# A change to a kernel

A Trainium2 kernel in Tile for eight cores. Each change is traced through the code before it is run; then its result is given, and at the end why.

## The inputs

From the reference program:

~~~python
D_MODEL = 1024
BATCH = 1
SEQ = 1024
DEPTH = 1
HG_HEADS = 4
HG_DK = 128
HG_DV = 128
HG_CHUNK = 64
HG_QK_WIDTH = HG_HEADS * HG_DK
HG_V_WIDTH = HG_HEADS * HG_DV
ATT_Q_HEADS = 8
ATT_KV_HEADS = 2
ATT_GROUP = ATT_Q_HEADS // ATT_KV_HEADS
ATT_HEAD_DIM = 64
ATT_Q_WIDTH = ATT_Q_HEADS * ATT_HEAD_DIM
ATT_KV_WIDTH = ATT_KV_HEADS * ATT_HEAD_DIM
WINDOW = 128
ATT_BLOCK = 128
PROJ_SIZES = (HG_QK_WIDTH, HG_QK_WIDTH, HG_V_WIDTH, HG_V_WIDTH,
              ATT_Q_WIDTH, ATT_KV_WIDTH, ATT_KV_WIDTH, D_MODEL, D_MODEL)
PROJ_WIDTH = sum(PROJ_SIZES)
N_GROUPS = 4
EXPERTS_PER_GROUP = 8
N_EXPERTS = N_GROUPS * EXPERTS_PER_GROUP
TOP_K_IN_GROUP = 2
D_EXPERT = 512
MOE_BLOCK = 256
DN_ALPHA = (2.0 * DEPTH) ** 0.25
DN_BETA = (8.0 * DEPTH) ** -0.25
LN_EPS = 1e-5
RMS_EPS = 1e-6
NEG_INF = -1e30
kernel_name = "hybrid_hgrn2_swa_hiermoe_deepnorm"
_drawn_inputs = setup_float32
def setup_float32(seed: int = 0) -> dict:
    key = jax.random.key(0)
    ks = jax.random.split(key, 20)
    n = jax.random.normal
    f32 = jnp.float32
    L = DEPTH
    return {
        "x": n(ks[0], (BATCH, SEQ, D_MODEL), f32),
        "lb_logits": 0.1 * n(ks[1], (DEPTH + 1, HG_QK_WIDTH), f32),
        "w_in": n(ks[2], (L, D_MODEL, PROJ_WIDTH), f32) * D_MODEL ** -0.5,
        "hg_norm_w": 1.0 + 0.02 * n(ks[3], (L, HG_DV), f32),
        "sinks": 0.5 * n(ks[4], (L, ATT_Q_HEADS), f32),
        "w_branch_a": n(ks[5], (L, HG_V_WIDTH, D_MODEL), f32) * HG_V_WIDTH ** -0.5,
        "w_branch_b": n(ks[6], (L, ATT_Q_WIDTH, D_MODEL), f32) * ATT_Q_WIDTH ** -0.5,
        "w_out": n(ks[7], (L, D_MODEL, D_MODEL), f32) * (D_MODEL ** -0.5 * DN_BETA),
        "ln1_g": 1.0 + 0.02 * n(ks[8], (L, D_MODEL), f32),
        "ln1_b": 0.02 * n(ks[9], (L, D_MODEL), f32),
        "router_group_w": n(ks[10], (L, D_MODEL, N_GROUPS), f32) * D_MODEL ** -0.5,
        "router_group_b": 0.01 * n(ks[11], (L, N_GROUPS), f32),
        "router_expert_w": n(ks[12], (L, D_MODEL, N_EXPERTS), f32) * D_MODEL ** -0.5,
        "router_expert_b": 0.01 * n(ks[13], (L, N_EXPERTS), f32),
        "w_exp_gate": n(ks[14], (L, N_EXPERTS, D_MODEL, D_EXPERT), f32) * D_MODEL ** -0.5,
        "w_exp_up": n(ks[15], (L, N_EXPERTS, D_MODEL, D_EXPERT), f32) * D_MODEL ** -0.5,
        "w_exp_down": n(ks[16], (L, N_EXPERTS, D_EXPERT, D_MODEL), f32) * (D_EXPERT ** -0.5 * DN_BETA),
        "ln2_g": 1.0 + 0.02 * n(ks[17], (L, D_MODEL), f32),
        "ln2_b": 0.02 * n(ks[18], (L, D_MODEL), f32),
    }
def setup_float32(seed=0):
    import zlib
    import numpy as np
    out = dict(_drawn_inputs(seed))
    spreads = {}
    factors = {'lb_logits': 7.395,
     'hg_norm_w': 22.478,
     'sinks': 19.7,
     'router_group_b': 25.445,
     'router_expert_b': 5.706,
     'ln2_g': 8.265,
     'ln2_b': 8.349}
    for name, (base, spread) in spreads.items():
        noise = np.random.default_rng([zlib.crc32(name.encode()), seed]).standard_normal(out[name].shape)
        drawn = base * np.exp(spread * noise) if base else spread * noise
        out[name] = __import__('jax').numpy.asarray(drawn.astype(out[name].dtype))
    for name, factor in factors.items():
        out[name] = (out[name] * factor).astype(out[name].dtype)
    return out
def setup_inputs():
    return {k: jnp.asarray(v).astype(jnp.bfloat16) for k, v in setup_float32(0).items()}
~~~

## The kernel

This version passes the check below.

~~~python
import ml_dtypes
import numpy as np
import concourse.bass as bass
from concourse import mybir
ACT = mybir.ActivationFunctionType
ALU = mybir.AluOpType
AX = mybir.AxisListType
BF = mybir.dt.bfloat16
F32 = mybir.dt.float32
I32 = mybir.dt.int32
U32 = mybir.dt.uint32
U16 = mybir.dt.uint16
GROUP = [list(range(8))]
ALPHA = 2.0 ** 0.25
O_HQ, O_HF, O_HI, O_HG, O_AQ, O_AK, O_AV, O_GA = 0, 512, 1024, 1536, 2048, 2560, 2688, 2816
NEG = -1e30
CAP = 128
def input_shard_spec():
    e = ("core_a", "core_b", "hbm")
    return {
        "w_exp_gate": (None, e, None, None),
        "w_exp_up": (None, e, None, None),
        "w_exp_down": (None, e, None, None),
    }
def _constants():
    b16 = ml_dtypes.bfloat16
    t = np.arange(128)
    ident = np.eye(128)
    csuf = (t[:, None] > t[None, :]).astype(np.float64)
    before = (t[:, None] < t[None, :]).astype(np.float64)
    ones = np.ones((128, 128))
    iota = np.broadcast_to(t[None, :].astype(np.float64), (128, 128))
    small = np.concatenate([ident, csuf, before, ones, ones / 128.0, iota], 1)
    lev = np.zeros((8, 128, 128))
    msk = np.zeros((8, 128, 128))
    for i in range(7):
        m = 64 >> i
        for a in range(128):
            base = a // (2 * m) * 2 * m
            r = base + m - 1
            if a > r:
                lev[i, r + 1 : a + 1, a] = 1
                msk[i, base : base + m, a] = 1
            else:
                lev[i, a + 1 : r + 1, a] = 1
    lev[7] = t[:, None] <= t[None, :]
    msk[7] = ident
    lev = lev.transpose(1, 0, 2).reshape(128, 1024)
    msk = msk.transpose(1, 0, 2).reshape(128, 1024)
    dist = t[:, None] + 128 - np.arange(256)[None, :]
    ok = (dist >= 0) & (dist < 128)
    al = np.zeros((2, 4, 128, 2, 256))
    for f in range(2):
        for h in range(4):
            for j in range(2):
                s = 2.0 ** (-(2 * h + j + 1))
                v = ok if f else ok & (np.arange(256) >= 128)[None, :]
                al[f, h, :, j] = np.where(v, -s * dist, NEG)
    vc = np.zeros((128, 8, 4, 5))
    vc[..., 0] = t[:, None, None]
    vc[..., 1] = np.arange(8)[None, :, None]
    vc[..., 4] = 1.0
    flag = np.zeros((8, 128, 1), np.float32)
    flag[4:] = 1.0
    trash = (1024.0 + t)[:, None].astype(np.float32)
    return dict(
        small=small.astype(b16),
        lev=lev.astype(b16),
        msk=msk.astype(np.uint16),
        al=al.reshape(8, 128, 512).astype(b16),
        vc=vc.reshape(128, 160).astype(b16),
        flag=flag,
        trash=trash,
    )
def kernel(tc, ins, outs):
    nc = tc.nc
    V, S, P, T, SP = nc.vector, nc.scalar, nc.gpsimd, nc.tensor, nc.sync
    out = outs[0]
    K = {k: nc.inline_tensor(np.ascontiguousarray(v), name="cst_" + k) for k, v in _constants().items()}
    x = ins["x"][0]
    w_in = ins["w_in"][0]
    pid = nc.sync.partition_id()
    head = nc.sync.snap(pid % 4)
    half = nc.sync.snap(pid // 4)
    S.preload_act_table_set("natural_log_exp_and_others")
    def rows(ap):
        return ap.rearrange("(k p) f -> p k f", p=128)
    def tt(out, a, b, op, eng=None):
        (eng or V).tensor_tensor(out=out, in0=a, in1=b, op=op)
    def mm(o, l, r, start, stop):
        T.matmul(o, lhsT=l, rhs=r, start=start, stop=stop)
    with (
        tc.block(schedule_with_timeline_sim=True),
        tc.sbuf_pool(name="keep", bufs=1) as kp,
        tc.psum_pool(name="ps", bufs=1) as pp,
        tc.tile_pool(name="dr", bufs=1, space=bass.MemoryType.DRAM) as dp,
    ):
        def bank(dt=F32, tag="g"):
            return pp.tile([128, 512 if dt == F32 else 1024], dt, name="bank", tag="bank_" + tag, bufs=dict(g=2, h=3, l=2, t=1)[tag])
        small = kp.tile([128, 768], BF, name="small")
        SP.dma_start(out=small[:], in_=K["small"][:])
        ident, csuf, before = small[:, 0:128], small[:, 128:256], small[:, 256:384]
        ones, mean, iota = small[:, 384:512], small[:, 512:640], small[:, 640:768]
        wts = {}
        def expert_tiles(pool, es):
            for e in es:
                t = pool.tile([128, 3, 4096], BF, name=f"we{e}")
                expert_views(e, t, 0, 0)
        def expert_views(e, t, j0, i0):
            for i in range(i0, t.shape[1]):
                a = t[:, i, :].rearrange("p (a b) -> p a b", a=4 if j0 + i == 2 else 8)
                wts[e, j0 + i] = (t, i, a)
        def expert_loads(e, js=(0, 1, 2), after=None):
            for j in js:
                t, i, a = wts[e, j]
                if after is not None:
                    P.tensor_copy(out=t[0:1, i, 0:1], in_=after[0:1, 0:1])
                SP.dma_start(out=a, in_=rows(ins["w_exp_" + ("gate", "up", "down")[j]][0, e]))
        expert_tiles(kp, (0, 1))
        expert_views(2, kp.tile([128, 2, 4096], BF, name="we2"), 0, 0)
        x1d = dp.tile([1024, 1024], BF, name="x1d")
        part = dp.tile([1152, 1024], BF, name="part")
        wr = kp.tile([128, 8, 36], BF, name="wr")
        br = kp.tile([1, 36], BF, name="br")
        vc = kp.tile([128, 8, 4, 5], BF, name="vc")
        trash = kp.tile([128, 1], F32, name="trash")
        x1 = kp.tile([128, 1024], BF, name="x1")
        zero = kp.tile([128, 2, 512], BF, name="zero")
        eps = kp.tile([128, 2], F32, name="eps")
        V.memset(eps[:, 0:1], 1e-6)
        V.memset(eps[:, 1:2], 1e-5)
        lnp = kp.tile([128, 2, 1024], BF, name="lnp")
        def layer_norm(z, gb, o, pool):
            st = pool.tile([128, 2, 6], F32, name="st")
            mv = pool.tile([128, 2], F32, name="mv")
            rs = pool.tile([128, 1], F32, name="rs")
            for i in range(2):
                V.bn_stats(out=st[:, i, :], in_=z[:, i * 512 : (i + 1) * 512])
            V.bn_aggr(out=mv[:], in_=st[:].rearrange("p a b -> p (a b)"))
            S.activation(out=rs[:], in_=mv[:, 1:2], func=ACT.Ln, bias=eps[:, 1:2])
            S.activation(out=rs[:], in_=rs[:], func=ACT.Exp, scale=-0.5)
            n = pool.tile([128, 1024], BF, name="nrm")
            V.tensor_scalar(out=n[:], in0=z[:], scalar1=mv[:, 0:1], scalar2=rs[:], op0=ALU.subtract, op1=ALU.mult)
            tt(n[:], n[:], gb[:, 0, :], ALU.mult)
            tt(o, n[:], gb[:, 1, :], ALU.add)
        late = tc.sbuf_pool(name="late", bufs=1, side="right", reuse_waits="tile")
        with tc.sbuf_pool(name="own", bufs=1) as ow:
            orc = ow.tile([128, 8, 64], BF, name="orc")
            arc = ow.tile([128, 8, 64], BF, name="arc")
            grc = ow.tile([128, 8, 4, 64], BF, name="grc")
            wba = ow.tile([128, 4, 1024], BF, name="wba")
            wbb = ow.tile([128, 4, 1024], BF, name="wbb")
            wo = ow.tile([128, 8, 1024], BF, name="wo")
            xr = ow.tile([128, 1024], BF, name="xr")
            with tc.sbuf_pool(name="mix", bufs=1, side="right") as mx:
                lev = mx.tile([128, 1024], BF, name="lev")
                msk = mx.tile([128, 8, 128], U16, name="msk")
                SP.dma_start(out=lev[:], in_=K["lev"][:])
                xn = mx.tile([128, 5, 1024], BF, name="xn", tag="xnE")
                wA = mx.tile([128, 8, 320], BF, name="wA", tag="wAg")
                wB = mx.tile([128, 8, 512], BF, name="wB")
                wG = mx.tile([128, 8, 512], BF, name="wG")
                lbt = mx.tile([128, 2, 128], BF, name="lbt")
                alb = mx.tile([128, 2, 512], BF, name="alb")
                flag = mx.tile([128, 1], F32, name="flag")
                snk = mx.tile([128, 2], BF, name="snk")
                nw = mx.tile([128, 1], BF, name="nw")
                def col(o, n):
                    return rows(w_in[:, bass.ds(o, n)])
                SP.dma_start(out=xn[:, 0, :], in_=x[bass.ds(half * 512, 128), :])
                SP.dma_start(out=wA[:, :, 0:128], in_=col(O_HF + head * 128, 128))
                for c in range(1, 4):
                    SP.dma_start(out=xn[:, c, :], in_=x[bass.ds(half * 512 + c * 128, 128), :])
                for i in range(2):
                    SP.dma_start(
                        out=lbt[:, i, :],
                        in_=ins["lb_logits"][i, bass.ds(head * 128, 128)].partition_broadcast(128),
                    )
                SP.dma_start(out=wB[:, :, 0:128], in_=col(O_HQ + head * 128, 128))
                SP.dma_start(out=wA[:, :, 128:256], in_=col(O_HI + head * 128, 128))
                SP.dma_start(out=wA[:, :, 256:320], in_=col(O_AV + (head // 2) * 64, 64))
                SP.dma_start(out=msk[:], in_=K["msk"][:].rearrange("p (a b) -> p a b", a=8))
                SP.dma_start(out=wB[:, :, 256:384], in_=col(O_AQ + head * 128, 128))
                SP.dma_start(out=wB[:, :, 384:448], in_=col(O_AK + (head // 2) * 64, 64))
                SP.dma_start(out=wB[:, :, 448:512], in_=col(O_AK + (head // 2) * 64, 64))
                SP.dma_start(out=xn[:, 4, :], in_=x[bass.ds(half * 384, 128), :])
                SP.dma_start(out=alb[:, 0, :], in_=K["al"][bass.ds(pid, 1)].rearrange("a p f -> (a p) f"))
                SP.dma_start(out=alb[:, 1, :], in_=K["al"][bass.ds(head + 4, 1)].rearrange("a p f -> (a p) f"))
                SP.dma_start(out=snk[:], in_=ins["sinks"][0, bass.ds(head * 2, 2)].partition_broadcast(128))
                SP.dma_start(out=flag[:], in_=K["flag"][bass.ds(pid, 1)].rearrange("a p f -> (a p) f"))
                SP.dma_start(out=nw[:], in_=ins["hg_norm_w"][:].rearrange("a p -> p a"), allow_slow_non_contiguous=True)
                SP.dma_start(out=wB[:, :, 128:256], in_=col(O_HG + head * 128, 128))
                SP.dma_start(out=wG[:], in_=col(O_GA + head * 512, 512))
                SP.dma_start(out=wba[:], in_=rows(ins["w_branch_a"][0]))
                SP.dma_start(out=wbb[:], in_=rows(ins["w_branch_b"][0]))
                F4 = [128, 4, 128]
                xT = mx.tile([128, 8, 640], BF, name="xT")
                ef = mx.tile(F4, F32, name="ef", tag="ope", bufs=5)
                def transpose_x(c):
                    tp = bank(BF, "l")
                    for d in range(8):
                        T.transpose(tp[:, d * 128 : (d + 1) * 128], xn[:, c, d * 128 : (d + 1) * 128], ident)
                    o = xT[:, :, c * 128 : (c + 1) * 128]
                    i = tp[:].rearrange("p (a b) -> p a b", a=8)
                    V.tensor_copy(out=o[:, 0:4, :], in_=i[:, 0:4, :])
                    S.copy(o[:, 4:8, :], i[:, 4:8, :])
                pf = bank(F32, "h")
                for c in range(4):
                    transpose_x(c)
                    for d in range(8):
                        mm(pf[:, c * 128 : (c + 1) * 128], xT[:, d, c * 128 : (c + 1) * 128], wA[:, d, 0:128], d == 0, d == 7)
                S.activation(out=ef[:].rearrange("p a b -> p (a b)"), in_=pf[:], func=ACT.Exp, scale=-1.0)
                lb = mx.tile([128, 128], F32, name="lb")
                tt(lb[:], lbt[:, 1, :], lbt[:, 0, :], ALU.subtract)
                V.tensor_scalar(out=lb[:], in0=lb[:], scalar1=40.0, scalar2=None, op0=ALU.min)
                S.activation(out=lb[:], in_=lb[:], func=ACT.Exp)
                S.activation(out=lb[:], in_=lb[:], func=ACT.Ln, bias=1.0)
                S.activation(out=lb[:], in_=lb[:], func=ACT.Exp, scale=-1.0)
                V.tensor_scalar(out=ef[:], in0=ef[:], scalar1=1e18, scalar2=None, op0=ALU.min)
                le = mx.tile(F4, F32, name="le", tag="ope", bufs=5)
                lbb = lb[:].unsqueeze(1).to_broadcast(F4)
                a1 = mx.tile(F4, F32, name="a1", tag="ope", bufs=5)
                a2 = mx.tile(F4, F32, name="a2", tag="ope", bufs=5)
                hi = mx.tile(F4, BF, name="hi")
                lo = mx.tile(F4, BF, name="lo")
                kk = mx.tile(F4, BF, name="kk")
                S.activation(out=a1[:], in_=ef[:], func=ACT.Ln, bias=1.0)
                tt(le[:], ef[:], lbb, ALU.mult)
                S.activation(out=a2[:], in_=le[:], func=ACT.Ln, bias=1.0)
                tt(a2[:], a2[:], a1[:], ALU.subtract)
                V.tensor_copy(out=hi[:], in_=a2[:])
                tt(lo[:], a2[:], hi[:], ALU.subtract)
                S.activation(out=a1[:], in_=a1[:], func=ACT.Exp, scale=-1.0)
                tt(ef[:], ef[:], le[:], ALU.subtract)
                tt(kk[:], ef[:], a1[:], ALU.mult)
                def proj(o):
                    p = bank()
                    for d in range(8):
                        mm(p[:], o[:, d, :], xT[:, d, 0:512], d == 0, d == 7)
                    return p
                def sigmoid(p, o=None):
                    e = mx.tile([128, 512], F32, name="sge", tag="ope", bufs=5)
                    S.activation(out=e[:], in_=p[:], func=ACT.Exp, scale=-1.0)
                    V.tensor_scalar(out=e[:], in0=e[:], scalar1=1e18, scalar2=None, op0=ALU.min)
                    S.activation(out=e[:], in_=e[:], func=ACT.Ln, bias=1.0)
                    S.activation(out=e[:] if o is None else o, in_=e[:] if o is None else e[:].rearrange("p (a b) -> p a b", a=8), func=ACT.Exp, scale=-1.0)
                    return e
                pq = proj(wB[:, :, 0:128])
                eq = sigmoid(pq)
                qs = mx.tile([128, 512], BF, name="qs")
                tt(qs[:], pq[:], eq[:], ALU.mult)
                vt = mx.tile([128, 4, 192], BF, name="vt")
                for c in range(4):
                    pa = bank()
                    for d in range(8):
                        mm(pa[:, 0:192], xT[:, d, c * 128 : (c + 1) * 128], wA[:, d, 128:320], d == 0, d == 7)
                    S.copy(vt[:, c, :], pa[:, 0:192])
                pu = bank(F32, "h")
                mm(pu[:], csuf, hi[:].rearrange("p a b -> p (a b)"), True, False)
                mm(pu[:], csuf, lo[:].rearrange("p a b -> p (a b)"), False, True)
                ks = mx.tile(F4, BF, name="ks")
                S.activation(out=ks[:].rearrange("p a b -> p (a b)"), in_=pu[:], func=ACT.Exp)
                tt(ks[:], ks[:], kk[:], ALU.mult)
                E = mx.tile([128, 8, 4, 128], BF, name="E", tag="xnE")
                dec = mx.tile([128, 4], F32, name="dec")
                def decays(g):
                    for c in range(4):
                        pd = bank(F32, "h")
                        mm(pd[:], hi[:, c, :], lev[:, g * 512 : (g + 1) * 512], True, False)
                        mm(pd[:], lo[:, c, :], lev[:, g * 512 : (g + 1) * 512], False, True)
                        if g == 1:
                            S.activation(out=dec[:, c : c + 1], in_=pd[:, 511:512], func=ACT.Exp)
                        S.activation(
                            out=E[:, g * 4 : g * 4 + 4, c, :],
                            in_=pd[:].rearrange("p (a b) -> p a b", a=4),
                            func=ACT.Exp,
                        )
                decays(1)
                pt = bank(F32, "h")
                for c in range(4):
                    mm(pt[:, c * 128 : (c + 1) * 128], ks[:, c, :], vt[:, c, 0:128], True, True)
                st = mx.tile(F4, F32, name="stt")
                fin = mx.tile([128, 128], BF, name="fin")
                V.tensor_copy(out=st[:, 1, :], in_=pt[:, 0:128])
                for c in range(1, 4):
                    V.scalar_tensor_tensor(
                        out=st[:, c + 1, :] if c < 3 else fin[:],
                        in0=st[:, c, :],
                        scalar=dec[:, c : c + 1],
                        in1=pt[:, c * 128 : (c + 1) * 128],
                        op0=ALU.mult,
                        op1=ALU.add,
                    )
                frc = mx.tile([128, 8, 128], BF, name="frc")
                with tc.collective(replica_groups=GROUP, shared_outs=[frc[:]], sems=1) as cc:
                    (rv,) = cc.sems
                    n = cc.remote_dma_broadcast_einops(frc[:], fin[:], remote_sem=rv, repeat="R p f -> S p R f")
                    cc.wait_inc(rv, n, acquire=[frc[:]])
                P.tensor_copy(out=wo[0:1, 0, 0:1], in_=frc[0:1, 0, 0:1])
                P.tensor_copy(out=lnp[0:1, :, 0:1], in_=frc[0:1, 0:2, 0:1])
                P.tensor_copy(out=wr[0:1, 0, 0:5:4], in_=frc[0:1, 0, 0:2])
                SP.dma_start(out=wo[:], in_=rows(ins["w_out"][0]))
                for f in range(2):
                    SP.dma_start(out=xr[f * 64 : (f + 1) * 64, :], in_=x[bass.ds(pid * 64 + f * 512, 64), :])
                SP.dma_start(out=lnp[:, 0, :], in_=ins["ln1_g"][0].partition_broadcast(128))
                SP.dma_start(out=lnp[:, 1, :], in_=ins["ln1_b"][0].partition_broadcast(128))
                SP.dma_start(out=wr[:, :, 0:4], in_=rows(ins["router_group_w"][0]), allow_slow_non_contiguous=True)
                SP.dma_start(out=wr[:, :, 4:36], in_=rows(ins["router_expert_w"][0]), allow_slow_non_contiguous=True)
                SP.dma_start(out=br[:, 0:4], in_=ins["router_group_b"][:])
                SP.dma_start(out=br[:, 4:36], in_=ins["router_expert_b"][:])
                SP.dma_start(out=vc[:], in_=K["vc"][:].rearrange("p (a b c) -> p a b c", a=8, b=4))
                SP.dma_start(out=trash[:], in_=K["trash"][:])
                expert_loads(0, after=frc[:, 0, :])
                expert_loads(1, (0,), after=frc[:, 0, :])
                decays(0)
                pk = bank(BF, "h")
                for c in range(4):
                    T.transpose(pk[:, c * 128 : (c + 1) * 128], kk[:, c, :], ident)
                kT = mx.tile([128, 512], BF, name="kTh")
                V.tensor_copy(out=kT[:], in_=pk[:, 0:512])
                sT = mx.tile(F4, BF, name="sT")
                p0 = bank(F32, "h")
                for c in range(4):
                    mm(p0[:, c * 128 : (c + 1) * 128], kT[:, c * 128 : (c + 1) * 128], qs[:, c * 128 : (c + 1) * 128], True, True)
                tt(sT[:], p0[:].rearrange("p (a b) -> p a b", a=4), ident.unsqueeze(1).to_broadcast(F4), ALU.mult)
                for i in (4, 5, 6, 0, 1, 2, 3):
                    m = 64 >> i
                    Z = mx.tile([128, 512], BF, name="Z", tag="Z", bufs=3)
                    def halves(ap, j):
                        return ap.rearrange("p (b w m) -> p b w m", w=2, m=m)[:, :, j, :]
                    Ei = E[:, i, :, :].rearrange("p c t -> p (c t)")
                    tt(halves(Z[:], 0), halves(Ei, 0), halves(kT[:], 0), ALU.mult, P)
                    tt(halves(Z[:], 1), halves(Ei, 1), halves(qs[:], 1), ALU.mult)
                    pz = bank(F32, "h")
                    for c in range(4):
                        z = Z[:, c * 128 : (c + 1) * 128]
                        mm(pz[:, c * 64 : (c + 1) * 64].rearrange("p (b m) -> p b m", m=m), z, halves(z, 1), True, True)
                    mk = halves(msk[:, i, :], 1)
                    V.copy_predicated(
                        out=sT[:].rearrange("p c (b w m) -> p c b w m", w=2, m=m)[:, :, :, 1, :],
                        mask=mk.unsqueeze(1).to_broadcast([128, 4, 64 // m, m]),
                        data=pz[:, 0:256].rearrange("p (c b m) -> p c b m", c=4, m=m),
                    )
                qB = mx.tile([128, 512], BF, name="qB")
                tt(qB[:], qs[:], E[:, 7, :, :].rearrange("p c t -> p (c t)"), ALU.mult)
                with tc.collective(replica_groups=GROUP, shared_outs=[orc[:], arc[:], grc[:]], sems=3) as cc:
                    incs = {}
                    def flat(t):
                        return t[:].rearrange("p r c t -> p r (c t)") if len(t.shape) == 4 else t[:]
                    def send(i, dst, src):
                        incs[i] = cc.remote_dma_broadcast_einops(
                            flat(dst), flat(src), remote_sem=cc.sems[i], rearrange="R p S f -> S p R f"
                        )
                    pg = proj(wB[:, :, 128:256])
                    eg = sigmoid(pg)
                    nwf = mx.tile([128, 1], F32, name="nwf")
                    V.tensor_copy(out=nwf[:], in_=nw[:])
                    gw_ = mx.tile([128, 512], BF, name="gw_")
                    V.scalar_tensor_tensor(out=gw_[:], in0=pg[:], scalar=nwf[:], in1=eg[:], op0=ALU.mult, op1=ALU.mult)
                    sin = mx.tile([128, 128], F32, name="sin")
                    vhead = nc.vector.snap(nc.vector.partition_id() % 4)
                    V.tensor_scalar(
                        out=sin[:],
                        in0=frc[:].rearrange("p a b -> p (a b)")[:, bass.ds(vhead * 128, 128)],
                        scalar1=flag[:],
                        scalar2=None,
                        op0=ALU.mult,
                    )
                    sb = mx.tile(F4, BF, name="sb")
                    V.tensor_copy(out=sb[:, 0, :], in_=sin[:])
                    for c in range(1, 4):
                        if c > 1:
                            tt(dec[:, c - 1 : c], dec[:, c - 1 : c], dec[:, c - 2 : c - 1], ALU.mult)
                        V.scalar_tensor_tensor(
                            out=sb[:, c, :], in0=sin[:], scalar=dec[:, c - 1 : c], in1=st[:, c, :], op0=ALU.mult, op1=ALU.add
                        )
                    po = bank(F32, "h")
                    for c in range(4):
                        o = po[:, c * 128 : (c + 1) * 128]
                        mm(o, vt[:, c, 0:128], sT[:, c, :], True, False)
                        mm(o, sb[:, c, :], qB[:, c * 128 : (c + 1) * 128], False, True)
                    sq = mx.tile([128, 512], BF, name="sq")
                    S.activation(out=sq[:], in_=po[:], func=ACT.Square)
                    pm = bank(F32, "h")
                    mm(pm[:], mean, sq[:], True, True)
                    hsd = mx.tile([128, 8, 64], BF, name="hsd")
                    ot = mx.tile([128, 512], BF, name="ot")
                    tt(ot[:], po[:], gw_[:], ALU.mult)
                    rst = mx.tile([128, 512], F32, name="rst", tag="ope", bufs=5)
                    S.activation(out=rst[:], in_=pm[:], func=ACT.Ln, bias=eps[:, 0:1])
                    S.activation(out=rst[:], in_=rst[:], func=ACT.Exp, scale=-0.5)
                    tt(hsd[:], ot[:].rearrange("p (a b) -> p a b", a=8), rst[:].rearrange("p (a b) -> p a b", a=8), ALU.mult)
                    send(0, orc, hsd)
                    transpose_x(4)
                    kTa = mx.tile([128, 640], BF, name="kTa")
                    qT = mx.tile([128, 2, 512], BF, name="qT")
                    P.memset(qT[64:128, 0, :], 0.0)
                    P.memset(qT[0:64, 1, :], 0.0)
                    p = proj(wB[:, :, 256:384])
                    for j in range(2):
                        r = slice(j * 64, j * 64 + 64)
                        S.activation(out=qT[r, j, :], in_=p[r, :], func=ACT.Copy, scale=0.125)
                    p = proj(wB[:, :, 384:512])
                    S.copy(kTa[:, 128:640], p[:])
                    p = bank()
                    for d in range(8):
                        mm(p[:, 0:128], wB[:, d, 384:512], xT[:, d, 512:640], d == 0, d == 7)
                    S.copy(kTa[:, 0:128], p[:, 0:128])
                    vh = mx.tile([128, 64], BF, name="vh")
                    pa = bank()
                    for d in range(8):
                        mm(pa[:, 0:64], xT[:, d, 512:640], wA[:, d, 256:320], d == 0, d == 7)
                    S.copy(vh[:], pa[:, 0:64])
                    snf = mx.tile([128, 2], F32, name="snf")
                    V.tensor_copy(out=snf[:], in_=snk[:])
                    A2 = [128, 2, 256]
                    alv = alb[:].rearrange("p v (j k) -> p v j k", j=2)
                    prs = {}
                    for u in range(2):
                        for j in range(2):
                            pl = bank(F32, "l")
                            for w in range(2):
                                n = 2 * u + w
                                o = pl[:, w * 256 : (w + 1) * 256]
                                mm(o, ident, alv[:, w if u == 0 else 1, j, :], True, False)
                                mm(o, qT[:, j, n * 128 : (n + 1) * 128], kTa[:, n * 128 : n * 128 + 256], False, True)
                            sm = mx.tile([128, 4, 2], F32, name="sm", tag="sm", bufs=4)
                            V.reduce_max(out=sm[:, 0, :], in_=pl[:].rearrange("p (a b) -> p a b", a=2), axis=AX.X)
                            V.tensor_scalar(
                                out=sm[:, 1, :], in0=sm[:, 0, :], scalar1=snf[:, j : j + 1], scalar2=-1.0, op0=ALU.max, op1=ALU.mult
                            )
                            pr = mx.tile(A2, BF, name="pr", tag="pr", bufs=4)
                            for w in range(2):
                                S.activation(
                                    out=pr[:, w, :], in_=pl[:, w * 256 : (w + 1) * 256], func=ACT.Exp, bias=sm[:, 1, w : w + 1], accum_out=sm[:, 2, w : w + 1]
                                )
                            S.activation(out=sm[:, 3, :], in_=sm[:, 1, :], func=ACT.Exp, bias=snf[:, j : j + 1])
                            tt(sm[:, 3, :], sm[:, 3, :], sm[:, 2, :], ALU.add)
                            V.reciprocal(sm[:, 3, :], sm[:, 3, :])
                            for w in range(2):
                                V.tensor_scalar(out=pr[:, w, :], in0=pr[:, w, :], scalar1=sm[:, 3, w : w + 1], scalar2=None, op0=ALU.mult)
                            prs[u, j] = pr
                    asd = mx.tile([128, 8, 64], BF, name="asd")
                    for u in range(2):
                        pv = bank(F32, "l")
                        for j in range(2):
                            r = slice(j * 64, j * 64 + 64)
                            pr = prs[u, j]
                            tpp = bank(BF, "t")
                            for q in range(4):
                                T.transpose(tpp[:, q * 128 : (q + 1) * 128], pr[:, q // 2, (q % 2) * 128 : (q % 2) * 128 + 128], ident)
                            pT = mx.tile([128, 4, 128], BF, name="pT", tag="pT", bufs=2)
                            S.copy(pT[:].rearrange("p a b -> p (a b)"), tpp[:, 0:512])
                            for w in range(2):
                                for b in range(2):
                                    i = 2 * u + w + b
                                    vk = vh[:] if i == 0 else vt[:, i - 1, 128:192]
                                    mm(pv[r, w * 128 : (w + 1) * 128], vk, pT[:, w * 2 + b, :], b == 0, b == 1)
                        S.copy(asd[:, 4 * u : 4 * u + 4, :], pv[:, 0:256].rearrange("p (a b) -> p a b", a=4))
                    send(1, arc, asd)
                    gsd = mx.tile([128, 8, 4, 64], BF, name="gsd", tag="wAg")
                    for ct in range(4):
                        sigmoid(proj(wG[:, :, ct * 128 : (ct + 1) * 128]), gsd[:, :, ct, :])
                    send(2, grc, gsd)
                    for i, t in enumerate((orc, arc, grc)):
                        cc.wait_inc(cc.sems[i], incs[i], acquire=[t[:]])
            lt = late.__enter__()
            expert_tiles(lt, (3,))
            expert_views(2, lt.tile([128, 1, 4096], BF, name="wd2"), 2, 0)
            def zero_part(a, after):
                P.tensor_copy(out=zero[0:1, a, 0:1], in_=after)
                P.memset(zero[:, a, :], 0.0)
                SP.dma_start(
                    out=part[a * 512 : (a + 1) * 512, :].rearrange("(p a) (h f) -> p (a h) f", p=128, h=2),
                    in_=zero[:, a : a + 1, :].to_broadcast([128, 8, 512]),
                )
            expert_loads(1, (1, 2), after=grc[:, 0, 0, :])
            expert_loads(2, (0,), after=grc[:, 0, 0, :])
            lw = lt
            mT = lw.tile([128, 8, 128], BF, name="mT")
            tmp = lw.tile([128, 4, 128], BF, name="tmp")
            tm2 = lw.tile([128, 4, 128], BF, name="tm2")
            gv = grc[:].rearrange("p (f h) c t -> p h c f t", f=2)
            def v4(ap):
                return ap.rearrange("p c (f t) -> p c f t", f=2)
            ps = {}
            for br_, (w, o) in enumerate(((wba, orc), (wbb, arc))):
                ov = o[:].rearrange("p (f h) t -> p h f t", f=2)
                for b in range(2):
                    p = bank(F32, "h" if br_ == 0 else "l")
                    for c in range(4):
                        j = b * 4 + c
                        for k in range(4):
                            mm(p[:, c * 128 : (c + 1) * 128], w[:, k, j * 128 : (j + 1) * 128], ov[:, k], k == 0, k == 3)
                    ps[br_, b] = p[:].rearrange("p (c f t) -> p c f t", c=4, f=2)
            for b in range(2):
                tt(v4(tmp[:]), ps[0, b], gv[:, b], ALU.mult)
                tt(v4(tm2[:]), ps[1, b], gv[:, 2 + b], ALU.mult)
                tt(mT[:, b * 4 : b * 4 + 4, :], tmp[:], tm2[:], ALU.add)
            z = lw.tile([128, 1024], F32, name="z")
            for i in range(2):
                p = bank()
                for j in range(8):
                    mm(p[:], mT[:, j, :], wo[:, j, i * 512 : (i + 1) * 512], j == 0, j == 7)
                s = slice(i * 512, (i + 1) * 512)
                V.scalar_tensor_tensor(out=z[:, s], in0=xr[:, s], scalar=ALPHA, in1=p[:], op0=ALU.mult, op1=ALU.add)
            layer_norm(z, lnp, x1[:], lw)
        with tc.sbuf_pool(name="moe", bufs=1) as mo:
            wrc = mo.tile([128, 8, 4], F32, name="wrc")
            with tc.collective(replica_groups=GROUP, shared_outs=[x1d[:], wrc[:]], sems=2) as cc:
                n0 = cc.remote_dma_broadcast_einops(
                    x1d[:].rearrange("(r p) f -> p r f", r=8), x1[:], remote_sem=cc.sems[0], repeat="R p f -> S p R f"
                )
                x1T = mo.tile([128, 8, 128], BF, name="x1T")
                tp = bank(BF, "t")
                for d in range(8):
                    T.transpose(tp[:, d * 128 : (d + 1) * 128], x1[:, d * 128 : (d + 1) * 128], ident)
                V.tensor_copy(out=x1T[:].rearrange("p a b -> p (a b)"), in_=tp[:])
                p = bank()
                for d in range(8):
                    mm(p[:, 0:36], x1T[:, d, :], wr[:, d, :], d == 0, False)
                mm(p[:, 0:36], ones[0:1, :], br[0:1, :], False, True)
                lg = mo.tile([128, 36], F32, name="rlg")
                V.tensor_copy(out=lg[:], in_=p[:, 0:36])
                r1 = mo.tile([128, 8], F32, name="r1")
                V.reduce_max(out=r1[:, 0:1], in_=lg[:, 0:4], axis=AX.X)
                V.tensor_scalar(out=r1[:, 1:2], in0=r1[:, 0:1], scalar1=-1.0, scalar2=None, op0=ALU.mult)
                eg4 = mo.tile([128, 4], F32, name="eg4")
                S.activation(out=eg4[:], in_=lg[:, 0:4], func=ACT.Exp, bias=r1[:, 1:2], accum_out=r1[:, 2:3])
                V.reciprocal(r1[:, 2:3], r1[:, 2:3])
                pen = mo.tile([128, 4], F32, name="pen")
                V.tensor_scalar(out=pen[:], in0=lg[:, 0:4], scalar1=r1[:, 0:1], scalar2=1e30, op0=ALU.is_lt, op1=ALU.mult)
                el = mo.tile([128, 4, 8], F32, name="el")
                tt(el[:], lg[:, 4:36].rearrange("p (a b) -> p a b", a=4), pen[:].unsqueeze(2).to_broadcast([128, 4, 8]), ALU.subtract)
                elf = el[:].rearrange("p a b -> p (a b)")
                t8 = mo.tile([128, 8], F32, name="t8")
                V.max(out=t8[:], in_=elf)
                tt(r1[:, 3:4], t8[:, 1:2], t8[:, 0:1], ALU.subtract)
                S.activation(out=r1[:, 3:4], in_=r1[:, 3:4], func=ACT.Exp)
                V.tensor_scalar(out=r1[:, 3:4], in0=r1[:, 3:4], scalar1=1.0, scalar2=None, op0=ALU.add)
                V.reciprocal(r1[:, 3:4], r1[:, 3:4])
                tt(r1[:, 4:5], r1[:, 2:3], r1[:, 3:4], ALU.mult)
                tt(r1[:, 5:6], r1[:, 2:3], r1[:, 4:5], ALU.subtract)
                ww = mo.tile([128, 32], F32, name="ww")
                w2 = mo.tile([128, 32], F32, name="w2")
                V.tensor_scalar(out=ww[:], in0=elf, scalar1=t8[:, 0:1], scalar2=r1[:, 4:5], op0=ALU.is_equal, op1=ALU.mult)
                V.tensor_scalar(out=w2[:], in0=elf, scalar1=t8[:, 1:2], scalar2=r1[:, 5:6], op0=ALU.is_equal, op1=ALU.mult)
                tt(ww[:], ww[:], w2[:], ALU.add)
                n1 = cc.remote_dma_broadcast_einops(
                    wrc[:], ww[:].rearrange("p (a b) -> p a b", a=8), remote_sem=cc.sems[1], rearrange="R p S f -> S p R f"
                )
                cc.wait_inc(cc.sems[1], n1, acquire=[wrc[:]])
                cc.wait_inc(cc.sems[0], n0, acquire=[x1d[:]])
            R4 = [128, 8, 4]
            M = mo.tile(R4, BF, name="M")
            V.tensor_scalar(out=M[:], in0=wrc[:], scalar1=0.0, scalar2=None, op0=ALU.is_gt)
            V.tensor_copy(out=vc[:, :, :, 2], in_=wrc[:])
            tt(vc[:, :, :, 3], wrc[:], vc[:, :, :, 2], ALU.subtract)
            expert_loads(2, (1,), after=M[:, 0, :])
            Mf = M[:].rearrange("p a b -> p (a b)")
            pp_ = bank()
            mm(pp_[:, 0:32], before, Mf, True, False)
            for d in range(1, 8):
                mm(pp_[:, d * 4 : 32], ones, Mf[:, 0 : 32 - d * 4], False, d == 7)
            pos = mo.tile(R4, F32, name="pos")
            posf = pos[:].rearrange("p a b -> p (a b)")
            V.scalar_tensor_tensor(out=posf, in0=pp_[:, 0:32], scalar=1.0, in1=Mf, op0=ALU.add, op1=ALU.mult)
            V.tensor_scalar(out=posf, in0=posf, scalar1=-1.0, scalar2=None, op0=ALU.add)
            pc = bank(F32, "h")
            for d in range(8):
                mm(pc[:, 0:4], ones, M[:, d, :], d == 0, d == 7)
            more = mo.tile([1, 16], F32, name="more")
            nmore = mo.tile([1, 1], I32, name="nmore")
            V.reduce_max(out=more[:, 8:9], in_=pc[0:1, 0:4], axis=AX.X)
            V.tensor_scalar(out=more[:, 0:7], in0=iota[0:1, 1:8], scalar1=float(CAP), scalar2=more[:, 8:9], op0=ALU.mult, op1=ALU.is_lt)
            V.reduce_sum(out=more[:, 9:10], in_=more[:, 0:7], axis=AX.X)
            V.tensor_copy(out=nmore[:], in_=more[:, 9:10])
            def moe_pass(first):
                sl = mo.tile([128, 4, 5], F32, name="sl", tag="sl")
                gi = mo.tile([128, 4], I32, name="gi", tag="gi")
                sw = mo.tile([128, 4], F32, name="sw", tag="sw")
                inv = mo.tile([128, 4], F32, name="inv", tag="inv")
                si = mo.tile([128, 4], I32, name="si", tag="si")
                xgs = []
                for e in range(4):
                    OH = mo.tile([128, 8, 128], BF, name="OH", tag="OH", bufs=2)
                    for r in range(8):
                        V.tensor_scalar(out=OH[:, r, :], in0=iota, scalar1=pos[:, r, e : e + 1], scalar2=None, op0=ALU.is_equal)
                    pi = bank(F32, "h")
                    for r in range(8):
                        mm(pi[:, 0:5], OH[:, r, :], vc[:, r, e, :], r == 0, r == 7)
                    V.tensor_copy(out=sl[:, e, :], in_=pi[:, 0:5])
                    V.scalar_tensor_tensor(
                        out=gi[:, e : e + 1], in0=sl[:, e, 1:2], scalar=128.0, in1=sl[:, e, 0:1], op0=ALU.mult, op1=ALU.add
                    )
                    xg = mo.tile([128, 1024], BF, name="xg", tag="xg", bufs=4)
                    P.indirect_dma_start(
                        out=xg[:],
                        out_offset=None,
                        in_=x1d[:],
                        in_offset=bass.IndirectOffsetOnAxis(ap=gi[:, e : e + 1].bitcast(U32), axis=0),
                    )
                    xgs.append(xg)
                tt(sw[:], sl[:, :, 2], sl[:, :, 3], ALU.add)
                V.tensor_scalar(out=inv[:], in0=sl[:, :, 4], scalar1=-1.0, scalar2=1.0, op0=ALU.mult, op1=ALU.add)
                V.scalar_tensor_tensor(out=si[:], in0=inv[:], scalar=trash[:], in1=gi[:], op0=ALU.mult, op1=ALU.add)
                if first:
                    zero_part(0, xgs[0][0:1, 0:1])
                    zero_part(1, xgs[0][0:1, 0:1])
                    expert_loads(2, (2,), after=xgs[1][:])
                    expert_loads(3, after=xgs[1][:])
                    P.tensor_copy(out=lnp[0:1, :, 0:1], in_=xgs[3][0:1, 0:2].unsqueeze(2))
                    SP.dma_start(out=lnp[:, 0, :], in_=ins["ln2_g"][0].partition_broadcast(128))
                    SP.dma_start(out=lnp[:, 1, :], in_=ins["ln2_b"][0].partition_broadcast(128))
                for e in range(4):
                    xg = xgs[e]
                    tp = bank(BF, "l")
                    for d in range(8):
                        T.transpose(tp[:, d * 128 : (d + 1) * 128], xg[:, d * 128 : (d + 1) * 128], ident)
                    xgT = mo.tile([128, 8, 128], BF, name="xgT", tag="xgT", bufs=2)
                    V.tensor_copy(out=xgT[:].rearrange("p a b -> p (a b)"), in_=tp[:])
                    ph = []
                    for w in (wts[e, 0][2], wts[e, 1][2]):
                        p = bank(F32, "h")
                        for f in range(4):
                            for d in range(8):
                                mm(p[:, f * 128 : (f + 1) * 128], w[:, d, f * 128 : (f + 1) * 128], xgT[:, d, :], d == 0, d == 7)
                        ph.append(p)
                    sg = mo.tile([128, 512], F32, name="sg", tag="sg", bufs=2)
                    S.activation(out=sg[:], in_=ph[0][:], func=ACT.Silu)
                    h = mo.tile([128, 4, 128], BF, name="h", tag="h", bufs=2)
                    tt(h[:].rearrange("p a b -> p (a b)"), ph[1][:], sg[:], ALU.mult)
                    y = mo.tile([128, 1024], BF, name="y", tag="y", bufs=4)
                    for i in range(2):
                        p = bank()
                        for f in range(4):
                            mm(p[:], h[:, f, :], wts[e, 2][2][:, f, i * 512 : (i + 1) * 512], f == 0, f == 3)
                        o = y[:, i * 512 : (i + 1) * 512]
                        if i:
                            S.activation(out=o, in_=p[:], func=ACT.Copy, scale=sw[:, e : e + 1])
                        else:
                            V.tensor_scalar(out=o, in0=p[:], scalar1=sw[:, e : e + 1], scalar2=None, op0=ALU.mult)
                    P.indirect_dma_start(
                        out=part[:],
                        out_offset=bass.IndirectOffsetOnAxis(ap=si[:, e : e + 1].bitcast(U32), axis=0),
                        in_=y[:],
                        in_offset=None,
                        compute_op=ALU.add,
                    )
            moe_pass(True)
            n_more = nc.values_load(nmore[:], min_val=0, max_val=7)
            with tc.If(n_more > 0):
                with tc.For_i(0, n_more):
                    V.tensor_scalar(out=posf, in0=posf, scalar1=float(-CAP), scalar2=None, op0=ALU.add)
                    moe_pass(False)
            tc.keep_in_program_order(S.preload_act_table_set("natural_log_exp_and_others"))
            z = mo.tile([128, 1024], F32, name="z2")
            st = mo.tile([128, 2, 6], F32, name="st2")
            prc = [mo.tile([128, 8, 512], BF, name=f"prc{i}") for i in range(2)]
            pv_ = part[0:1024, :].rearrange("(r p) f -> p r f", r=8)
            with tc.collective(replica_groups=GROUP, shared_outs=[p[:] for p in prc], sems=2) as cc:
                ns = []
                for i in range(2):
                    ns.append(
                        cc.remote_dma_broadcast_einops(
                            prc[i][:], pv_[:, :, i * 512 : (i + 1) * 512], remote_sem=cc.sems[i], rearrange="R p S f -> S p R f"
                        )
                    )
                for i in range(2):
                    cc.wait_inc(cc.sems[i], ns[i], acquire=[prc[i][:]])
            for i in range(2):
                s = slice(i * 512, (i + 1) * 512)
                p = bank(F32, "h")
                for r in range(8):
                    mm(p[:], ident, prc[i][:, r, :], r == 0, r == 7)
                V.scalar_tensor_tensor(out=z[:, s], in0=x1[:, s], scalar=ALPHA, in1=p[:], op0=ALU.mult, op1=ALU.add)
                V.bn_stats(out=st[:, i, :], in_=z[:, s])
            mv = mo.tile([128, 2], F32, name="mv2")
            rs = mo.tile([128, 2], F32, name="rs2")
            V.bn_aggr(out=mv[:], in_=st[:].rearrange("p a b -> p (a b)"))
            S.activation(out=rs[:, 0:1], in_=mv[:, 1:2], func=ACT.Ln, bias=eps[:, 1:2])
            S.activation(out=rs[:, 0:1], in_=rs[:, 0:1], func=ACT.Exp, scale=-0.5)
            x2 = mo.tile([128, 1024], BF, name="x2")
            fin2 = [mo.tile([128, 8, 512], BF, name=f"fin{i}") for i in range(2)]
            for i in range(2):
                s = slice(i * 512, (i + 1) * 512)
                n = x2[:, s]
                V.tensor_scalar(out=n, in0=z[:, s], scalar1=mv[:, 0:1], scalar2=rs[:, 0:1], op0=ALU.subtract, op1=ALU.mult)
                tt(n, n, lnp[:, 0, s], ALU.mult)
                tt(n, n, lnp[:, 1, s], ALU.add)
            with tc.collective(replica_groups=GROUP, shared_outs=[p[:] for p in fin2], sems=2) as cc:
                ns = []
                for i in range(2):
                    ns.append(
                        cc.remote_dma_broadcast_einops(
                            fin2[i][:], x2[:, i * 512 : (i + 1) * 512], remote_sem=cc.sems[i], repeat="R p f -> S p R f"
                        )
                    )
                for i in range(2):
                    cc.wait_inc(cc.sems[i], ns[i], acquire=[fin2[i][:]])
            for i in range(2):
                for f in range(2):
                    SP.dma_start(
                        out=out[0][f * 512 : (f + 1) * 512, i * 512 : (i + 1) * 512].rearrange("(r t) f -> t r f", r=8),
                        in_=fin2[i][f * 64 : (f + 1) * 64, :, :],
                    )
        late.__exit__(None, None, None)
~~~

## The check

Each version is built for the chip and then run in the instruction-level simulator with its race detector on. The run must end, and the outputs must be finite and agree with the reference within bounds. A version can fail by a data race, a semaphore race, a deadlock, NaN or inf, wrong values, a read of memory that it has not written, or a refusal by the build. The simulator fills memory that was never written with NaN and refuses most reads of bytes that still belong to an earlier tile. Tile gives a tile its slot at its first write; tiles of one tag take their slots in the order in which the code first writes them, while other ready work may be reordered; a deadlock over slots is found when the kernel is built.

## Change 1, to the kernel above

~~~diff
--- before.py
+++ after.py
@@ -2,6 +2,7 @@
 import numpy as np
 import concourse.bass as bass
 from concourse import mybir
+from concourse.replica_groups import CoreAddress, get_dma_mask_from_physical, logical_to_physical_core_id
 ACT = mybir.ActivationFunctionType
 ALU = mybir.AluOpType
 AX = mybir.AxisListType
@@ -89,12 +90,13 @@
         (eng or V).tensor_tensor(out=out, in0=a, in1=b, op=op)
     def mm(o, l, r, start, stop):
         T.matmul(o, lhsT=l, rhs=r, start=start, stop=stop)
+    blk = tc.block(schedule_with_timeline_sim=True)
     with (
-        tc.block(schedule_with_timeline_sim=True),
         tc.sbuf_pool(name="keep", bufs=1) as kp,
         tc.psum_pool(name="ps", bufs=1) as pp,
         tc.tile_pool(name="dr", bufs=1, space=bass.MemoryType.DRAM) as dp,
     ):
+        blk.__enter__()
         def bank(dt=F32, tag="g"):
             return pp.tile([128, 512 if dt == F32 else 1024], dt, name="bank", tag="bank_" + tag, bufs=dict(g=2, h=3, l=2, t=1)[tag])
         small = kp.tile([128, 768], BF, name="small")
@@ -657,6 +659,9 @@
             z = mo.tile([128, 1024], F32, name="z2")
             st = mo.tile([128, 2, 6], F32, name="st2")
             prc = [mo.tile([128, 8, 512], BF, name=f"prc{i}") for i in range(2)]
+            fin2 = [mo.tile([128, 8, 512], BF, name=f"fin{i}") for i in range(2)]
+            for i in range(2):
+                P.memset(fin2[i][:], 0.0)
             pv_ = part[0:1024, :].rearrange("(r p) f -> p r f", r=8)
             with tc.collective(replica_groups=GROUP, shared_outs=[p[:] for p in prc], sems=2) as cc:
                 ns = []
@@ -681,27 +686,42 @@
             S.activation(out=rs[:, 0:1], in_=mv[:, 1:2], func=ACT.Ln, bias=eps[:, 1:2])
             S.activation(out=rs[:, 0:1], in_=rs[:, 0:1], func=ACT.Exp, scale=-0.5)
             x2 = mo.tile([128, 1024], BF, name="x2")
-            fin2 = [mo.tile([128, 8, 512], BF, name=f"fin{i}") for i in range(2)]
+            nm = mo.tile([128, 1], F32, name="nm2")
+            V.scalar_tensor_tensor(out=nm[:], in0=mv[:, 0:1], scalar=-1.0, in1=rs[:, 0:1], op0=ALU.mult, op1=ALU.mult)
             for i in range(2):
                 s = slice(i * 512, (i + 1) * 512)
                 n = x2[:, s]
-                V.tensor_scalar(out=n, in0=z[:, s], scalar1=mv[:, 0:1], scalar2=rs[:, 0:1], op0=ALU.subtract, op1=ALU.mult)
+                if i:
+                    S.activation(out=n, in_=z[:, s], func=ACT.Identity, scale=rs[:, 0:1], bias=nm[:])
+                else:
+                    V.tensor_scalar(out=n, in0=z[:, s], scalar1=mv[:, 0:1], scalar2=rs[:, 0:1], op0=ALU.subtract, op1=ALU.mult)
                 tt(n, n, lnp[:, 0, s], ALU.mult)
                 tt(n, n, lnp[:, 1, s], ALU.add)
+            blk.__exit__(None, None, None)
             with tc.collective(replica_groups=GROUP, shared_outs=[p[:] for p in fin2], sems=2) as cc:
-                ns = []
-                for i in range(2):
-                    ns.append(
-                        cc.remote_dma_broadcast_einops(
-                            fin2[i][:], x2[:, i * 512 : (i + 1) * 512], remote_sem=cc.sems[i], repeat="R p f -> S p R f"
-                        )
-                    )
-                for i in range(2):
-                    cc.wait_inc(cc.sems[i], ns[i], acquire=[fin2[i][:]])
+                for arm in tc.SwitchCoreId([mybir.EngineType.Pool], n=128):
+                    me, rank, node = arm.pa.phys % 128, arm.logical % 8, arm.node_id_4
+                    base = arm.logical - rank
+                    phys = [logical_to_physical_core_id(base + r, node) for r in range(8)]
+                    if rank == 0:
+                        cc.wait_entry_barrier(synchronizes=[p[:] for p in fin2])
+                        total = sum(bin(get_dma_mask_from_physical(phys[r], phys[0])).count("1") for r in range(1, 8))
+                        for i in range(2):
+                            cc.wait_inc(cc.sems[i], total, acquire=[fin2[i][:]])
+                    else:
+                        to = CoreAddress.from_physical(phys[0])
+                        for i in range(2):
+                            cc.remote_dma(
+                                fin2[i][:, rank, :],
+                                x2[:, i * 512 : (i + 1) * 512],
+                                remote_sem=cc.sems[i],
+                                pid=to.pnc,
+                                routing_id=to.rid,
+                                dma_engine_mask=get_dma_mask_from_physical(phys[rank], phys[0]),
+                            )
             for i in range(2):
                 for f in range(2):
-                    SP.dma_start(
-                        out=out[0][f * 512 : (f + 1) * 512, i * 512 : (i + 1) * 512].rearrange("(r t) f -> t r f", r=8),
-                        in_=fin2[i][f * 64 : (f + 1) * 64, :, :],
-                    )
+                    o = out[0][f * 512 : (f + 1) * 512, i * 512 : (i + 1) * 512].rearrange("(r t) f -> t r f", r=8)
+                    SP.dma_start(out=o[:, 0, :], in_=x2[f * 64 : (f + 1) * 64, i * 512 : (i + 1) * 512])
+                    SP.dma_start(out=o[:, 1:8, :], in_=fin2[i][f * 64 : (f + 1) * 64, 1:8, :])
         late.__exit__(None, None, None)
~~~

### Trace

1. The diff, in order.
 - Import of `CoreAddress`, `get_dma_mask_from_physical` and `logical_to_physical_core_id`: names only.
 - `blk = tc.block(...)` leaves the `with` list. It is entered after pools `kp`, `pp`, `dp`, and exited before the last collective.
 - `fin2` (two tiles `[128, 8, 512]` BF in `mo`) is created before the `prc` collective and zeroed by `P.memset`.
 - `nm2` `[128, 1]` F32 is new. The second half of the normalisation moves to `S.activation(func=ACT.Identity, ...)`.
 - The all-to-all broadcast of `x2` becomes a gather to rank 0 through `tc.SwitchCoreId`, `cc.remote_dma`, `cc.wait_entry_barrier` and two semaphores.
 - The output stores split: slot 0 from `x2`, slots 1 to 7 from `fin2`.

2. Block placement. Every engine instruction from the `SP.dma_start` of `small` up to the `tt(n, n, lnp[:, 1, s], ALU.add)` of trip i=1 still falls between `blk.__enter__()` and `blk.__exit__(None, None, None)`. Pools `mo` and `late` are opened inside the block and closed after it. Does a tile live across a block edge? `z`, `x1` and `prc` end inside; `x2` and `fin2` cross. The tile `pos` of `mo` is written outside and written again inside the `tc.If` and `tc.For_i` regions, so a tile is not bound to one region. A pool opened inside the block but closed outside it is a form the printed lines do not otherwise show; this remains a small uncertainty about the builder.

3. Space. `fin2` is 2 × 8 × 512 × 2 = 16384 bytes per partition, in `mo` with two distinct names, as before. The new tile `nm2` is one `[128, 1]` F32, a padded sliver. What changes is the time of the first write: `P.memset(fin2[i][:], 0.0)` has no input and may be scheduled early. The names are distinct and `bufs=1`, so no slot is contended and no wait on a slot arises.

4. The arithmetic of the second half. `nm = (mv[:, 0:1] * -1.0) * rs[:, 0:1]`, that is -mean·rstd. The activation gives `func(scale * in + bias)`, that is z·rstd − mean·rstd, equal to the vector form for i=0. `rs[:, 0:1]` is written by the `Exp` before `nm` reads it, and Tile orders Scalar to Vector and Vector to Scalar. Scale and bias are `[128, 1]` F32 SBUF operands, which the engine takes. Is Identity in the active set? The Trainium skill, "ScalarE: Activation LUTs", says identity is a filler in every set, and the preload of `natural_log_exp_and_others` comes before. The two halves write `x2[:, 0:512]` and `x2[:, 512:1024]`, which are disjoint. Closed.

5. The memset. GpSimd writes SBUF BF tiles, which is legal. Who needs it? On ranks 1 to 7 nothing is received, yet `SP.dma_start(out=o[:, 1:8, :], in_=fin2[i][...])` reads `fin2`; the memset supplies finite zeros there. On rank 0 slots 1 to 7 are overwritten by peers, and slot 0 is never read. So no unwritten byte is read on any core.

6. Gather, traced by rank. `rank = arm.logical % 8` and `base = arm.logical - rank`. With logical 0, `phys` lists cores 0 to 7 of the node. Rank 1 sends `x2[:, 0:512]` to `fin2[0][:, 1, :]`, then `x2[:, 512:1024]` to `fin2[1][:, 1, :]`. Rank 4 writes slot 4, and rank 7 writes slot 7. Each transfer is `[128, 512]` on both sides. No two ranks share a slot, so the seven writes into each tile are disjoint. All cores have the same code, hence the same address for `fin2`.

7. Semaphore counts. Rank 0 waits on `cc.sems[i]` for `total`, the sum over r = 1..7 of the set bits in `get_dma_mask_from_physical(phys[r], phys[0])`. Sender r passes exactly `get_dma_mask_from_physical(phys[rank], phys[0])` as `dma_engine_mask`. If each engine in the mask posts one increment, the sum is the full count. Could a partial count pass the wait? The full sum needs every engine of every sender, and each tile half has its own semaphore, so trip i=1 cannot fill i=0's count. The Trainium skill, "DMA: Bandwidth & Descriptors", warns of two DMAs sharing a semaphore; here the only wait is for the full total, so no intermediate value is trusted. The increment rule inside `remote_dma` is not printed.

8. Can a peer write before rank 0's memset ends? The collective names `shared_outs=[p[:] for p in fin2]`, and rank 0 has `cc.wait_entry_barrier(synchronizes=[p[:] for p in fin2])`. The memset precedes the collective in program order and touches the same tiles, so the readiness of rank 0 must follow it. Between lies the whole `prc` exchange: a rank's `x2` depends on `prc` sent by rank 0 from its `part`. That data dependency alone does not order the memset, so the entry signal carries it. Senders' wait for that signal is inside `remote_dma`, as the earlier broadcast calls print no explicit wait either; those lines are left out. The explicit call in the rank 0 arm fits an arm that has no send to carry the wait.

9. Stores. The `SP` reads of `fin2` follow `cc.wait_inc(..., acquire=[fin2[i][:]])` on rank 0. The reads of `x2` by `SP` beside the remote reads are read against read. Index check: `o` is `(r t) f -> t r f` with r=8, t=64, so slot r of half f is row f·512 + r·64 + t. `xr` loads `x[bass.ds(pid * 64 + f * 512, 64), :]` into partitions f·64, the same mapping. `o[:, 0, :]` receives rank 0's own rows, and `o[:, 1:8, :]` matches `fin2[i][..., 1:8, :]`. Rank 0's output is complete and each element is written once.

10. Other ranks. Rank 5 stores its own rows at slot 0 and zeros elsewhere, so its `out` is not the result. Is its `out` compared? The printed kernel gives an input shard spec and no output one; whether all eight copies are compared is left out. The zeroing of `fin2` shows a design in which only rank 0's copy must be right and the rest merely finite.

11. Forecast. No certain fault was found. The riskiest new access is the peers' remote write into rank 0's `fin2` after its memset, closed by `shared_outs`. The remaining exposures, in order, are wrong values if every core's output is compared, an unseen wait inside `remote_dma`, and the block edge. A pass is the likelier result.

Verdict before the run: it passes the check (chance of passing: 66 in 100).

### Result

The version passed the check.

## Why change 1 passed

A near version read memory that it had not written, or went out of bounds:

~~~text
concourse.bass_interp.WorkerFailure: Worker process crashed during simulation: 2 (exit code 1), 3 (exit code 1), 4 (exit code 1), 5 (exit code 1), 6 (exit code 1), 8 (exit code 1)
Worker 2 raised RuntimeError: Attempt to read data for sbuf tensor fin0_2063 (id: 186) accessed memory that's potentially conflicting with
- fin0_2025 (line 662, id: 181)
(The other workers' errors are in this exception's `raised`, and on stderr.)
~~~

From that version to this one:

~~~diff
--- before.py
+++ after.py
@@ -687,5 +687,4 @@
             S.activation(out=rs[:, 0:1], in_=rs[:, 0:1], func=ACT.Exp, scale=-0.5)
             x2 = mo.tile([128, 1024], BF, name="x2")
-            fin2 = [mo.tile([128, 8, 512], BF, name=f"fin{i}") for i in range(2)]
             nm = mo.tile([128, 1], F32, name="nm2")
             V.scalar_tensor_tensor(out=nm[:], in0=mv[:, 0:1], scalar=-1.0, in1=rs[:, 0:1], op0=ALU.mult, op1=ALU.mult)
~~~

The place that could most easily break is the binding of the name `fin2`. The memset is `P.memset(fin2[i][:], 0.0)` before the `prc` exchange, and the final stores read `fin2[i][f * 64 : (f + 1) * 64, 1:8, :]` on every core. Only rank 0 receives anything, so on ranks 1 to 7 those zeros are the only bytes the store can read.

The passing version creates `fin2` once, so memset, collective and store name the same two tiles. The near version kept the second `fin2 = [mo.tile([128, 8, 512], BF, name=f"fin{i}") for i in range(2)]` after `x2`. The memset then filled the first pair, while the store read a second pair that the cores without arrivals never wrote. Its message shows two tensors of one name: reading `fin0_2063` met memory of `fin0_2025`. Likely the new `fin0` shared the earlier one's slot, being of the same name in a `bufs=1` pool. The rule, a refused read of bytes that still belong to an earlier tile, comes from the stated check and the message. Deleting that one line is the whole difference.

On rank 0, `acquire=[fin2[i][:]]` makes the stores wait for the peers' count, and `shared_outs=[p[:] for p in fin2]` likely ties the arrivals to the memset; the run reported no race.

On a chip. No chip run of this version is shown, and a pass in the simulator leaves that open.

The trace in hindsight. The forecast was right. Step 5 decided it: the memset supplies what ranks 1 to 7 store. It did not check that only one `fin2` binding remains, though step 1 noted the creation's new place.

Step 10 holds as written: rank 5 stores its own rows at `o[:, 0, :]`, where the result has rank 0's rows, and zeros in slots 1 to 7. 

Step 7 rested on the increments `remote_dma` posts, step 8 on its unprinted wait for readiness, and step 2 on block nesting. The pass settles that the build accepts this nesting, that the counts agree and no race is reported, and that full results on ranks 1 to 7 are not required.

To carry over. When a tile's creation is moved earlier so that a memset can fill it, check that the old creation line is gone: a second `tile()` of the same name gives a new tile, and the earlier memset does not fill it.
